# A change to a kernel

A Trainium2 kernel in raw Bass. Each change is traced through the code before it is run; then its result is given, and at the end why.

## The inputs

From the reference program:

~~~python
D_MODEL = 2048
BATCH = 1
SEQ = 256
DEPTH = 1
SSM_GROUP = 16
SSM_WIDTH = D_MODEL // 2
SSM_GROUPS = SSM_WIDTH // SSM_GROUP
SSM_STATE = 64
DT_MIN = 0.001
DT_MAX = 0.1
N_HEADS = 16
QK_NOPE = 128
QK_ROPE = 64
V_HEAD = 128
Q_LORA = 512
KV_LORA = 512
ROPE_THETA = 10000.0
BLOCK_Q = 128
N_BRANCHES = 2
GATE_WIDTH = N_BRANCHES * D_MODEL
IN_WIDTH = SSM_WIDTH + Q_LORA + KV_LORA + QK_ROPE + GATE_WIDTH
D_FF = -(-8 * D_MODEL // (3 * 256)) * 256
DEEPNORM_ALPHA = (2.0 * DEPTH) ** 0.25
DEEPNORM_BETA = (8.0 * DEPTH) ** -0.25
LN_EPS = 1e-5
RMS_EPS = 1e-6
kernel_name = "hybrid_s5_mla_gated_deepnorm"
~~~

The reference program's inputs, by name, type and shape:

~~~text
x: float32 [1, 256, 2048]
positions: int32 [1, 256]
w_in: float32 [1, 2048, 6208]
ssm_lambda_re: float32 [1, 64, 64]
ssm_lambda_im: float32 [1, 64, 64]
ssm_log_dt: float32 [1, 64]
ssm_b_re: float32 [1, 64, 64, 16]
ssm_b_im: float32 [1, 64, 64, 16]
ssm_c_re: float32 [1, 64, 16, 64]
ssm_c_im: float32 [1, 64, 16, 64]
ssm_d: float32 [1, 64, 16]
w_glu: float32 [1, 1024, 4096]
q_norm_g: float32 [1, 512]
w_uq: float32 [1, 512, 3072]
kv_norm_g: float32 [1, 512]
w_ukv: float32 [1, 512, 4096]
w_out: float32 [1, 2048, 2048]
ln1_g: float32 [1, 2048]
ln1_b: float32 [1, 2048]
w_ffn_gate: float32 [1, 2048, 5632]
w_ffn_up: float32 [1, 2048, 5632]
w_ffn_down: float32 [1, 5632, 2048]
ln2_g: float32 [1, 2048]
ln2_b: float32 [1, 2048]
~~~

## The kernel

This version passes the check below. Parts that the changes do not touch are left out, as marked.

~~~python
from contextlib import ExitStack
import numpy as np
import concourse.bass as bass
from concourse import mybir
P = 128
TOK = 256
D = 2048
SSM_W, LORA, ROPE, HEADS = 1024, 512, 64, 16
GROUP, STATE = 16, 64
D_FF = 5632
ALPHA = 2.0 ** 0.25
LN_EPS, RMS_EPS = 1e-5, 1e-6
# ... lines 13 to 20 left out
PAIRS = SSM_W // (2 * GROUP)
# ... lines 22 to 24 left out
PT = PAIRS // HG
# ... lines 26 to 69 left out
class Steps:
    def __init__(self, eng, sem):
        self.eng, self.sem, self.base, self.n = eng, sem, 0, 0
    def __call__(self, ins):
        ins.then_inc(self.sem, 1)
        self.n += 1
    def wait(self):
        self.eng.wait_ge(self.sem, self.base + self.n)
# ... lines 78 to 83 left out
def build(nc, slabs, x, pos, consts, cols, ssm, ssm_b, ssm_c, ln_rows, out):
    with ExitStack() as ctx:
        def sem(name):
            return ctx.enter_context(nc.semaphore(name))
        base = 16512
        def at(name, off, shape, dt=F32):
            return nc.alloc_sbuf_tensor_at(name, shape, dt, offset=off)
# ... lines 91 to 108 left out
        rows = at("rows", a0, [P, 2, D])
        gb = at("gb", a0 + 16384, [P, 2, D])
        o = a0 + 32800
        col = at("col", o, [P, P_N]); o += 192
        a1 = beyond(o, FOLD_AT - 16)
        cT = folded_input("cT", a1, 2 * CT)
        half_way = a1 + 16416
        prod = at("prod", half_way, [P, 4, PT * NC])
        wpad = at("wpad", half_way, [P, 2, PT + 1, HALF])
        cosT = at("cosT", half_way + 8192, [P, PT, NC])
        sinT = at("sinT", half_way + 10240, [P, PT, NC])
        states = at("states", half_way + 12288, [P, 2, PT * NC])
        wtmpC = at("wtmpC", half_way + 8192, [P, 4, STEP * PT * GROUP])
        mixT = at("mixT", beyond(a1, 0), [P, KT, 2, TOK], F32R)
        hT = folded_input("hT", a1, KT)
        a2 = a1 + 32800
        kmat = at("kmat", a2, [P, PT, HALF])
        tmp = at("tmp", a2, [P, 4, TOK])
        a3 = beyond(a2 + 4096, 0)
        act = at("act", a3, [P, FT, 2, TOK], F32R)
        o = a3
        mla = at("mla", o, [P, KT, TOK])
        xrow = at("xrow", o, [P, 2, D]); o += 16384
        gate = at("gate", o, [P, KT, TOK]); o += 16384
        ustage = at("ustage", a3 + 16384, [P, UT, STEP, NC])
        zT = at("zT", o, [P, 10, TOK])
        tmpB = at("tmpB", o, [P, 7, TOK])
        qT = at("qT", o, [P, 4, TOK])
        kT = at("kT", o + 4096, [P, 4, TOK]); o += 10240
        u4 = at("u4", o, [P, PAIRS, NC + 1]); o += PAIRS * (NC + 1) * 4
        d4 = at("d4", o, [P, 4, UT]); o += 128
        yb = at("yb", o, [P, UT, STEP, NC])
        wtmpB = at("wtmpB", o, [P, 4, (STEP - 1) * PT * GROUP])
        turn = at("turn", o, [P, 2, TOK])
        wb = at("wb", o, [P, PT, 2, STATE])
        power = at("power", o + 6144, [P, 2, 6, PAIRS]); o += 8192
        yT = folded_input("yT", beyond(o, FOLD_AT - 16), UT)
        ca = at("ca", o, [P, 2, PT, HALF + GROUP])
# ... lines 147 to 159 stand in the diff
        ehi = at("ehi", early + EARLY * SLAB * 4, [P, EARLY, SLAB], F32R)
        elo = at("elo", early + 2 * EARLY * SLAB * 4, [P, EARLY, SLAB], F32R)
        lnrow = at("lnrow", a1, [P, D], F32R)
        scol = at("scol", a2, [P, 2, P], F32R)
        srow = at("srow", a2 + 1024, [P, 2, P], F32R)
        rdiag = at("rdiag", a2 + 2048, [P, 2, P])
        stats1 = at("stats1", a2 + 3072, [P, 5, 6])
        bpar = at("bpar", a1, [P, 2, PAIRS, GROUP])
        bprod = at("bprod", a1 + 4096, [P, 4, PAIRS * GROUP])
        posi = at("posi", a2, [P, TOK], I32)
        ang = at("ang", a2 + 1024, [P, 3, TOK])
        squares = at("squares", half_way + 8192, [P, 8, TOK])
        sqsum = at("sqsum", a1 + 4096, [P, 2, TOK])
        rinv = at("rinv", a2, [P, 2, TOK])
        ps = ctx.enter_context(nc.psum_tensor("ps", [P, 8, 512], F32))
        GEMM, BU, YP, SC, TP, OP = 0, 2, 4, 5, 6, 7
        SCORE = (SC, YP, SC, BU + 1)
        H_BANK = (2, 3, 4, 5, 6, 7, 1, 0)
        ident = cst[:, C_ID:C_ID + P]
        tvals = cst[:, C_T:C_T + TOK]
        raw_ready = [sem(f"raw_ready{s}") for s in range(RING)]
        hi_ready, lo_dve, slab_used = sem("hi_ready"), sem("lo_dve"), sem("slab_used")
        first_raw, second_raw = sem("first_raw"), sem("second_raw")
        first_hi, first_lo, second_hi, second_lo = (sem(n) for n in ("first_hi", "first_lo", "second_hi", "second_lo"))
        early_ready = [sem(f"early_ready{n}") for n in range(EARLY)]
        early_hi, early_lo, early_used = sem("early_hi"), sem("early_lo"), sem("early_used")
        h_shift, normed_act = sem("h_shift"), sem("normed_act")
        half_done, row_free = sem("half_done"), sem("row_free")
        tile_free = [sem(f"tile_free{b}") for b in range(2)]
        rope_read, glu_a_read = sem("rope_read"), sem("glu_a_read")
        in_x = [sem(f"in_x{n}") for n in range(6)]
        in_ident, in_cst, in_ssm, in_small, in_rows, in_gb = sem("in_ident"), sem("in_cst"), sem("in_ssm"), sem("in_small"), sem("in_rows"), sem("in_gb")
        out_stored = sem("out_stored")
        dve_step, act_step = sem("dve_step"), sem("act_step")
        xt_psum, xt_hi, xt_lo = sem("xt_psum"), sem("xt_hi"), sem("xt_lo")
        ssm_exp, ssm_phase, ssm_trig = sem("ssm_exp"), sem("ssm_phase"), sem("ssm_trig")
        rope_phase, rope_trig = sem("rope_phase"), sem("rope_trig")
        warm_ready, sq_sum = sem("warm_ready"), sem("sq_sum")
        sq_ready, ss_psum, rms_root, c_ready, c_hi, c_lo = (sem(n) for n in (
            "sq_ready", "ss_psum", "rms_root", "c_ready", "c_hi", "c_lo"))
        phase_ready, trig_ready, bu_psum, rotated, states_ready = (
            sem(n) for n in ("phase_ready", "trig_ready", "bu_psum", "rotated", "states_ready"))
        base_zero, u_zero, k_zero, in_u, in_d, in_y = (sem(n) for n in (
            "base_zero", "u_zero", "k_zero", "in_u", "in_d", "in_y"))
        last_u = sem("last_u")
        in_u_po, in_y_po = [sem(f"in_u_po{n}") for n in range(2)], sem("in_y_po")
        b_base, c_base, b_powers, c_powers, wt_psum, wb_ready, k_psum, k_ready, y_psum, y_ready = (sem(n) for n in (
            "b_base", "c_base", "b_powers", "c_powers", "wt_psum", "wb_ready", "k_psum", "k_ready", "y_psum", "y_ready"))
        qk_ready, scores, max_ready, exp_done, prob_ready, pt_psum, pt_copied = (
            sem(n) for n in ("qk_ready", "scores", "max_ready", "exp_done", "prob_ready",
# ... lines 210 to 215 stand in the diff
        var_ready, root_ready, normed, h_psum, h_dve, h_act, h_hi, h_lo, h_rows = (sem(n) for n in (
            "var_ready", "root_ready", "normed", "h_psum", "h_dve", "h_act", "h_hi", "h_lo", "h_rows"))
        ffn_silu, ffn_prod, act_hi, act_lo, out_ready = (sem(n) for n in (
            "ffn_silu", "ffn_prod", "act_hi", "act_lo", "out_ready"))
        out_split, last_half = sem("out_split"), sem("last_half")
        lnrow_hi, lnrow_lo, split_done, s_ready, s_psum, s_copied, diag_ready, x_psum, out_act = (sem(n) for n in (
            "lnrow_hi", "lnrow_lo", "split_done", "s_ready", "s_psum", "s_copied", "diag_ready", "x_psum", "out_act"))
        def half_of(h):
            return slice(HALF * h, HALF * h + HALF)
        def by_parity(a):
            return a.rearrange("p (m a) k -> p m a k", a=2)
        def spread_piece(eng, b, q, g, done, m0=0, m1=UT):
            h = g ^ (q % 2)
            eng.dma_start(u4[HALF * h + GROUP * b:HALF * h + GROUP * b + GROUP, 4 * m0 + q:4 * m1:4, 1:NC + 1],
                          ustage[32 * q + GROUP * g:32 * q + GROUP * g + GROUP, m0:m1, b, :]).then_inc(done, 16)
        def gather_piece(eng, m0, m1, p, done):
            b, q, g = p // 8, p // 2 % 4, p % 2
            h = g ^ (q % 2)
            eng.dma_start(yb[32 * q + GROUP * g:32 * q + GROUP * g + GROUP, m0:m1, b, :],
                          u4[HALF * h + GROUP * b:HALF * h + GROUP * b + GROUP, 4 * m0 + q:4 * m1:4, 1:NC + 1]
                          ).then_inc(done, 16)
        block = ctx.enter_context(nc.Block())
        @block.sync
        def _(sy):
            def load(at_dram, s, done, count):
                sy.wait_ge(done, count)
                sy.dma_start(raw[:, s:s + 1, :], slabs[bass.ds(at_dram, 1)].rearrange("a p n -> p a n")
                             ).then_inc(raw_ready[s], 16)
            def skip(s, done, count):
                sy.wait_ge(done, count)
                sy.sem_inc(raw_ready[s], 16)
            def late(v):
                return lo_dve, v - RING - GLU0 + LO_GLU + 1
            x_v = x.rearrange("(t p) d -> p t d", p=P)
            def load_x(n, c0, c1):
                t = n % 2
                sy.dma_start(xrow[:, t, c0:c1], x_v[:, t, c0:c1]).then_inc(in_x[n], 16)
            def load_half(n, s, h, done):
                cut = slice(h * 512, h * 512 + 512)
                sy.dma_start(raw[:, s:s + 1, cut], slabs[n:n + 1, :, cut].rearrange("a p n -> p a n")).then_inc(done, 16)
# ... lines 256 to 392 left out
        def low_part(eng, unit, v, s, done):
            eng.wait_ge(hi_ready, v + 1)
            unit.tensor_tensor(wlo[:, s, :], raw[:, s, :], whi[:, s, :].bitcast(F32), ALU.subtract
# ... lines 396 to 415 left out
        def _(ac):
            st = Steps(ac, act_step)
            def high(i, start, per, k, hole=(), empty=0):
# ... lines 419 to 429 left out
                nc.scalar.activation(whi[:, s, :], raw[:, s, :], ACT.Copy).then_inc(hi_ready, 1 + empty)
            def round_part(s, c0, c1):
                return nc.scalar.activation(whi[:, s, c0:c1], raw[:, s, c0:c1], ACT.Copy)
# ... lines 433 to 448 left out
            for k in range(8):
                ac.wait_ge(xt_psum, k + 1)
                nc.scalar.activation(xT[:, 2 * k:2 * k + 2, 0, :],
                                     ps[:, 2 + k % 6, :].rearrange("p (a t) -> p a t", a=2), ACT.Copy).then_inc(xt_hi, 1)
# ... lines 453 to 459 left out
            def front_copy(i, e, slot):
                ac.wait_ge(slab_used, FRONT0 + (3 + e if isinstance(i, int) and i == 0 else i * 4 + 2 * e + 2))
                nc.scalar.activation(zT[:, bass.ds(slot, 1), :], ps[:, e:e + 1, 0:TOK], ACT.Copy).then_inc(tile_free[e], 1)
            def u_copy(m):
                e = (m + 1) % 2
                ac.wait_ge(slab_used, FRONT0 + 2 * m + 20)
                nc.scalar.activation(ustage[:, m, :, :].rearrange("p j k -> p k j"),
                                     ps[:, e if m < UT - 1 else YP, 0:TOK].rearrange("p (k j) -> p k j", j=STEP), ACT.Copy
# ... lines 468 to 482 left out
            nc.scalar.activation(sp[:, 5, :], theta[:, 0:PAIRS], ACT.Sin, scale=TWO_PI).then_inc(ssm_trig, 1)
            st(nc.scalar.activation(sp[:, 6, :], theta[:, 0:PAIRS], ACT.Abs))
# ... lines 485 to 519 left out
            for m in range(8):
                ac.wait_ge(c_ready, m + 1)
                nc.scalar.activation(cT[:, m, 0, :], zT[:, m, :], ACT.Copy).then_inc(c_hi, 1)
# ... lines 523 to 537 left out
                    ac.wait_ge(phase_ready, n + 1)
                    nc.scalar.activation(sinT[:], cosT[:], ACT.Sin, scale=TWO_PI).then_inc(trig_ready, 1)
                    return
                ac.wait_ge(trig_ready, n * 3 + 1)
                nc.scalar.activation(cosT[:], cosT[:], ACT.Abs).then_inc(trig_ready, 1)
                ac.wait_ge(trig_ready, n * 3 + 2)
                nc.scalar.activation(cosT[:], cosT[:], ACT.Sin, scale=-TWO_PI,
                                     bias=cst[:, C_HALFPI:C_HALFPI + 1]).then_inc(trig_ready, 1)
            def gelu(m0, m1):
                ac.wait_ge(in_y, 16 * (32 if m0 == 0 else 32 + GATHER_SP))
                if m0:
                    ac.wait_ge(in_y_po, 16 * (32 - GATHER_SP))
                nc.scalar.activation(yb[:, m0:m1], yb[:, m0:m1], ACT.Gelu_apprx_tanh).then_inc(y_act, 1)
            def y_high(m):
                ac.wait_ge(y_act, 1 if m < UT - 2 else 2)
                ac.wait_ge(y_psum, HG)
                nc.scalar.activation(yT[:, m, 0, :].rearrange("p (k j) -> p j k", j=STEP), yb[:, m], ACT.Copy).then_inc(y_hi, 1)
            def head_turn(i, last=False):
                def hp(k):
                    high(i, HEAD0, HEAD_PER, k, (HEAD_HOLE,))
                def latent(k, to, h):
                    if h % 2 == 0:
                        ac.wait_ge(half_done, i * 6 + (k + h // 2 + 1))
                    else:
                        ac.wait_ge(slab_used, i * HEAD_PER + (HEAD0 + k + h // 2 + 1))
                    nc.scalar.activation(to[:, h, :], ps[:, h % 2, 0:TOK], ACT.Copy).then_inc(tile_free[h % 2], 1)
                def exps(h):
                    ac.wait_ge(max_ready, i * 4 + h + 1)
                    nc.scalar.activation(prob[:, 0:P], prob[:, 0:P], ACT.Exp, bias=sm[:, 2:3], scale=SM_SCALE,
                                         accum_out=sm[:, 4:5]).then_inc(exp_done, 1)
                    nc.scalar.activation(prob[:, P:384], prob[:, P:384], ACT.Exp, bias=sm[:, 3:4], scale=SM_SCALE,
                                         accum_out=sm[:, 5:6]).then_inc(exp_done, 1)
                def tanh_gate(g):
                    ac.wait_ge(slab_used, i * HEAD_PER + (HEAD0 + 10 + 2 * g))
                    if g == 4:
                        ac.wait_ge(in_u, 16 * 16)
                        ac.wait_ge(in_u_po[1], 16 * 16)
                    to = mla[:, bass.ds(i * 4 + g, 1), :] if g < 4 else gate[:, bass.ds(i * 4 + g - 4, 1), :]
# ... lines 576 to 582 stand in the diff
                    b_ = bbar[:, :, bass.ds(i * PT, PT), :]
                    nc.scalar.activation(wpad[:, :, 0:PT, HALF - GROUP:HALF], b_, ACT.Copy).then_inc(b_base, 1)
                    nc.scalar.activation(wpad[half_of(1), :, PT:PT + 1, HALF - GROUP:HALF],
                                         bbar[half_of(1), :, bass.ds(i * PT, 1), :], ACT.Copy).then_inc(b_base, 1)
                    nc.scalar.activation(wbase[:, :, :, 0:GROUP], b_, ACT.Copy).then_inc(b_base, 1)
                    nc.scalar.activation(ca[:, :, :, 0:GROUP].rearrange("p c n x -> p n c x"),
                                         cP[:, bass.ds(i * PT, PT), :, :], ACT.Copy).then_inc(c_base, 1)
                def weights_out(g):
                    ac.wait_ge(wt_psum, i * 2 + 2)
                    nc.scalar.activation(wb[:, :, g, :], ps[:, BU + g, :].rearrange("p (n s) -> p n s", n=PT), ACT.Copy
                                         ).then_inc(wb_ready, 1)
                def kernel_out():
                    ac.wait_ge(k_zero, 1)
                    ac.wait_ge(k_psum, i + 1)
                    for a in range(2):
                        for h in range(2):
                            from_ = ps[HALF * h:HALF * h + 32, (YP, SC)[a], 0:256].rearrange("p (m k) -> p m k", k=HALF)
                            for e in range(2):
                                nc.scalar.activation(by_parity(kmat[HALF * h + 32 * e:HALF * h + 32 * e + 32])[:, :, a, 32 * e:HALF],
                                                     from_[:, :, 0:HALF - 32 * e], ACT.Copy).then_inc(k_ready, 1)
                def values_out():
                    for t in range(2):
                        if t == 0:
# ... lines 606 to 612 stand in the diff
                latent(0, qT, 2)
                latent(0, qT, 3)
                base()
                latent(2, kT, 0)
                latent(2, kT, 1)
                hp(6)
                latent(2, kT, 2)
                latent(2, kT, 3)
                hp(7)
                weights_out(0)
                weights_out(1)
                kernel_out()
                hp(8)
                trig(i, 0)
                trig(i, 1)
                hp(9)
                values_out()
                hp(10)
                hp(11)
                for n in range(16):
                    if n % 2 == 1:
                        tanh_gate(n // 2)
                    hp(12 + n)
                    if n % 3 == 0 and n < 12:
                        exps(n // 3)
                    if n % 3 == 2 and n < 12:
                        copy_pt(n // 3)
                    if last and n == 11:
                        gelu(0, UT - 2)
                    if last and n in (11, 12, 13):
                        y_high(2 * (n - 11))
                        y_high(2 * (n - 11) + 1)
            for i in range(HG):
                head_turn(i, i == HG - 1)
            gelu(UT - 2, UT)
            for m in range(UT - 2, UT):
                y_high(m)
            def glu_high(i, k):
# ... lines 651 to 654 left out
            def mix_high(kt, e):
                ac.wait_ge(mix_sum, kt + 1)
                nc.scalar.activation(mixT[:, bass.ds(kt, 1), 0, :], tmpB[:, 4 + e:5 + e, :], ACT.Copy, scale=0.5).then_inc(mix_hi, 1)
# ... lines 658 to 680 left out
            for k in range(RING):
                high(3, OUT0, OUT_PER, k + RING)
                ac.wait_ge(early_ready[k], 16)
                nc.scalar.activation(ehi[:, k, :], eraw[:, k, :], ACT.Copy).then_inc(early_hi, 1)
# ... lines 685 to 700 left out
            for k in range(KT):
# ... lines 702 to 705 left out
                nc.scalar.activation(hT[:, k, 0, :], tmp[:, k % 4, :], ACT.Copy).then_inc(h_hi, 1)
                if k % 4 < 2:
                    scale(k + 2)
            def ffn_turn(i, first):
                for e in range(2):
# ... lines 711 to 722 left out
                    nc.scalar.activation(act[:, bass.ds(i * 2 + e, 1), 0, :], tmp[:, 3:4, :], ACT.Copy).then_inc(act_hi, 1)
# ... lines 724 to 727 left out
            for k in range(4):
                high(0, DOWN0, 4, k + RING)
                half, cut = slice(64 * (k // 2), 64 * (k // 2) + 64), slice(1024 * (k % 2), 1024 * (k % 2) + 1024)
                ac.wait_ge(slab_used, DOWN0)
                nc.scalar.activation(lnrow[half, cut], gb[half, k // 2, cut], ACT.Copy).then_inc(lnrow_hi, 1)
# ... lines 733 to 736 left out
            def s_copy(t, bank):
                ac.wait_ge(s_psum, t + 1)
                nc.scalar.activation(srow[:, t, :], ps[:, bank, 0:P], ACT.Copy).then_inc(s_copied, 1)
            def out_copy(t, n, bank, count):
                ac.wait_ge(x_psum, count)
                nc.scalar.activation(rows[:, t, n * 512:n * 512 + 512], ps[:, bank, :], ACT.Copy).then_inc(out_act, 1)
# ... lines 743 to 752 left out
        def _(pe):
            mm = nc.tensor.matmul
# ... lines 755 to 760 left out
            def fold_tile(bank, s, b, src, kts, first, last, whi=whi, wlo=wlo):
                for n, kt in enumerate(kts):
                    hi = whi[:, s, (b + n) * P:(b + n + 1) * P]
                    lo = wlo[:, s, (b + n) * P:(b + n + 1) * P]
                    mm(ps[:, bank, 0:TOK], hi, src[:, kt, 0, :], start=(first and n == 0), stop=False)
                    mm(ps[:, bank, 0:TOK], hi, src[:, kt, 1, :], start=False, stop=False)
                    ins = mm(ps[:, bank, 0:TOK], lo, src[:, kt, 0, :], start=False,
                             stop=(last and n == len(kts) - 1))
                return ins
            def row_tile(bank, s, t, src, kts, first, last, c0=0, c1=512):
                for n, kt in enumerate(kts):
# ... lines 772 to 774 left out
                    mm(o_, xh, hi, start=(first and n == 0), stop=False)
                    mm(o_, xh, lo, start=False, stop=False)
                    ins = mm(o_, xl, hi, start=False, stop=(last and n == len(kts) - 1))
                return ins
            def warm(n):
                for _ in range(n):
                    mm(ps[:, 1, 0:TOK], prob[:, 0:P], prob[:, P:P + TOK], start=True, stop=True)
# ... lines 782 to 839 left out
            for n in range(2):
                pe.wait_ge(sq_sum, n + 1)
                mm(ps[:, SC + n, 0:TOK], cst[:, C_ONES:C_ONES + P], sqsum[:, n, :], start=True, stop=True).then_inc(ss_psum, 1)
# ... lines 843 to 847 left out
            for i in range(HG):
# ... lines 849 to 873 left out
                def kernels():
# ... lines 875 to 880 left out
                    for m in range(PT // 2):
                        for first, cols_, n_cols in ((0, 0, GROUP), (1, GROUP, 3 * GROUP)):
                            for c in range(2):
                                for a in range(2):
                                    n = 2 * m + a
                                    for g in range(2):
                                        h = g ^ a
                                        weight = wpad[half_of(g), c, n, HALF - 32:HALF] if first else wbase[half_of(g), c, n, :]
                                        ins = mm(ps[HALF * h:HALF * h + 32, (YP, SC)[a], m * HALF + cols_:m * HALF + cols_ + n_cols],
                                                 weight, ca[half_of(g), c, n, 0:n_cols], start=(c == 0), stop=(c == 1))
                    ins.then_inc(k_psum, 1)
                def b_product():
# ... lines 893 to 895 left out
                    for m in range(PT // 2):
                        for c in range(2):
                            for a, g in ((0, 0), (0, 1), (1, 0), (1, 1)):
                                h = g ^ a
                                slot = (m - (1 if a == 0 and g == 1 else 0)) % (PT // 2)
                                ins = mm(ps[half_of(g), BU + a, c * 256 + m * NC:c * 256 + (m + 1) * NC],
# ... lines 902 to 904 left out
                def kernel_part(m, a, start):
                    n = 2 * m + a
                    for h in range(2):
                        ins = mm(ps[half_of(h), (BU, YP)[a], m * NC:(m + 1) * NC], kmat[half_of(h), n, :],
# ... lines 909 to 915 left out
                def y_product():
                    pe.wait_ge(odd_parts, i + 1)
                    pe.wait_ge(states_ready, i * 2 + 2)
                    def state_part(m, a, c):
                        n = 2 * m + a
                        for g in range(2):
                            ins = mm(ps[half_of(g ^ a), (BU, YP)[a], m * NC:(m + 1) * NC], ca[half_of(g), c, n, GROUP:GROUP + HALF],
                                     prod[half_of(g), 2 * c + 1, n * NC:(n + 1) * NC], start=False,
                                     stop=(c == 1 and (a == 0 or m == PT // 2 - 1)))
                        return ins
                    for m in range(PT // 2):
                        kernel_part(m, 0, True)
                        for c in range(2):
                            state_part(m, 0, c)
                            ins = state_part(m, 1, c)
                    ins.then_inc(y_psum, 1)
                score_blocks = ((0, 0, P), (1, P, 2 * P))
                def rotated_part(h, q, c0, n, start, stop):
                    return mm(ps[:, SCORE[h], c0:c0 + n], qr[half_of(h % 2), h // 2, q * P:(q + 1) * P],
                              zT[half_of(h % 2), 8 + h % 2, 0:n], start=start, stop=stop)
                def plain_part(h, q, c0, n, start, stop):
                    return mm(ps[:, SCORE[h], c0:c0 + n], qT[:, h, q * P:(q + 1) * P], kT[:, h, 0:n], start=start, stop=stop)
                def first_scores():
                    for b in range(2):
                        evicted(b, 4)
                    pe.wait_ge(qk_ready, i + 1)
                    pe.wait_ge(k_ready, i * 8 + 8)
                    for q, c0, n in score_blocks:
                        for h in range(2):
                            rotated_part(h, q, c0, n, q == 0, False)
                    for h in range(2):
                        for q, c0, n in score_blocks:
                            ins = plain_part(h, q, c0, n, False, q == 1)
                        ins.then_inc(scores, 1)
                def second_plain():
                    pe.wait_ge(max_ready, i * 4 + 1)
                    pe.wait_ge(rotated, i + 2)
                    for h in range(2, 4):
                        for q, c0, n in score_blocks:
                            plain_part(h, q, c0, n, q == 0, False)
                def second_rotated():
                    for q, c0, n in score_blocks:
                        for h in range(2, 4):
                            ins = rotated_part(h, q, c0, n, False, q == 1)
                            if q == 1:
# ... lines 961 to 979 stand in the diff
                        evicted(g % 2, 4 + g // 2)
                    if n == 0:
                        pe.wait_ge(rope_read, i + 1)
                    head_low(i, 8 + n)
                    ins = fold_tile(g % 2, (8 + n) % RING, 0, xT, range(8 * h, 8 * h + 8), h == 0, h == 1)
                    ins.then_inc(slab_used, 1)
                pe.wait_ge(c_lo, 8)
                latent_tiles(0, 0, 2, 0)
                latent_tiles(1, 1, 2, 0)
                latent_tiles(2, 2, 2, CT)
                latent_tiles(3, 3, 2, CT)
                latent_tiles(4, 4, 2, 0, extra=1)
                weight_turns()
                kernels()
                pe.wait_ge(o_read, i * 4 + 1)
                for h in range(2):
                    head_low(i, 6 + h)
                    for t in range(2):
                        ins = row_tile(TP + t, (6 + h) % RING, t, cT, range(CT + 2 * h, CT + 2 * h + 2), h == 0, h == 1)
                        if h == 1 and t == 0:
                            ins.then_inc(half_done, 1)
                    ins.then_inc(slab_used, 1)
                b_product()
                first_scores()
                for n in range(16):
                    gate_half(n)
                    if n % 3 == 2 and n < 12:
                        turn_probs(n // 3)
                    if n % 3 == 0 and 0 < n < 13:
                        values(n // 3 - 1)
                    if n == 6:
                        second_plain()
                        odd_kernel_parts()
                        second_rotated()
                        y_product()
            for half in (0, 1):
                for e in range(2):
# ... lines 1017 to 1160 left out
            def offset(t, n, bank, scaled):
                pe.wait_ge(s_copied, t + 1)
                cut = slice(n * 512, n * 512 + 512)
                ins = mm(ps[:, bank, :], srow[:, t, :], lnrow[:, cut], start=True, stop=not scaled)
                if scaled:
                    pe.wait_ge(diag_ready, t + 1)
                    ins = mm(ps[:, bank, :], rdiag[:, t, :], rows[:, t, cut], start=False, stop=True)
# ... lines 1168 to 1178 left out
        def _(ve):
# ... lines 1180 to 1184 left out
            def low_of(s, c0, c1):
                return V.tensor_tensor(wlo[:, s, c0:c1], raw[:, s, c0:c1], whi[:, s, c0:c1].bitcast(F32), ALU.subtract)
# ... lines 1187 to 1204 left out
            for k in range(8):
                ve.wait_ge(xt_hi, k + 1)
                V.tensor_tensor(xT[:, 2 * k:2 * k + 2, 1, :], ps[:, 2 + k % 6, :].rearrange("p (a t) -> p a t", a=2),
                                xT[:, 2 * k:2 * k + 2, 0, :].bitcast(F32), ALU.subtract).then_inc(xt_lo, 1)
# ... lines 1209 to 1219 left out
            def s5_angle():
# ... lines 1221 to 1225 left out
                st(V.tensor_scalar(w[1], w[1], MAGIC, None, ALU.subtract)); st.wait()
                V.tensor_tensor(theta[:, 0:PAIRS], w[0], w[1], ALU.subtract).then_inc(ssm_phase, 1)
# ... lines 1228 to 1231 left out
            def s5_coefficient():
# ... lines 1233 to 1243 left out
                st(V.tensor_tensor(w[1], w[4], w[3], ALU.subtract))
                st(V.tensor_tensor(w[0], w[0], w[2], ALU.mult)); st.wait()
                st(V.tensor_tensor(w[1], w[1], w[2], ALU.mult))
            def s5_powers():
# ... lines 1248 to 1255 left out
                st(V.tensor_tensor(bR, t[0], t[1], ALU.subtract))
# ... lines 1257 to 1263 left out
                for n in (0, 4):
                    st(V.tensor_tensor(power[:, 0, n, :], t[0], t[1], ALU.subtract))
                    st(V.tensor_tensor(power[:, 1, n, :], t[2], t[3], ALU.add))
                st(V.tensor_scalar(theta[:], theta[:], float(STEP), None, ALU.mult)); st.wait()
# ... lines 1268 to 1270 left out
                st(V.tensor_scalar(t[3], theta[:], MAGIC, None, ALU.add)); st.wait()
                st(V.tensor_tensor(power[:, 0, 5, :], t[0], t[1], ALU.subtract))
                st(V.tensor_scalar(power[:, 1, 5, :], t[2], 2.0, None, ALU.mult))
                st(V.tensor_scalar(t[3], t[3], MAGIC, None, ALU.subtract)); st.wait()
                st(V.tensor_tensor(theta[:], theta[:], t[3], ALU.subtract))
            def wide(a):
                return a.rearrange("p (n o) -> p n o", o=1).to_broadcast([P, PAIRS, GROUP])
            pr = [bprod[:, n, :].rearrange("p (a b) -> p a b", a=PAIRS) for n in range(4)]
# ... lines 1279 to 1285 left out
            def b_scaled():
                st.wait()
                st(V.tensor_tensor(bbar[:, 0], pr[0], pr[1], ALU.subtract))
                st(V.tensor_tensor(bbar[:, 1], pr[2], pr[3], ALU.add))
                st(V.tensor_scalar(cP[:, :, 1, :], cP[:, :, 1, :], -1.0, None, ALU.mult))
            def rope_angle():
# ... lines 1292 to 1294 left out
                st(V.tensor_scalar(ang[:, 1, :], ang[:, 1, :], MAGIC, None, ALU.subtract)); st.wait()
# ... lines 1296 to 1312 left out
            for n in range(2):
                for r, op in ((0, ALU.subtract), (32, ALU.add)):
# ... lines 1315 to 1336 left out
            for n in range(2):
                for m in range(CT * n, CT * n + CT):
                    ve.wait_ge(c_hi, m + 1)
                    V.tensor_tensor(cT[:, m, 1, :], zT[:, m, :], cT[:, m, 0, :].bitcast(F32), ALU.subtract).then_inc(c_lo, 1)
# ... lines 1341 to 1352 left out
            with ve.Fori(0, HG) as i:
# ... lines 1354 to 1371 left out
                def b_sums():
                    st.wait()
                    t = [of_blocks(wtmpB[:, n, :], STEP - 1) for n in range(4)]
                    for c, (one, two, op) in enumerate(((0, 1, ALU.subtract), (2, 3, ALU.add))):
# ... lines 1376 to 1382 left out
                def c_sums():
                    st.wait()
                    t = [of_blocks(wtmpC[:, n, :], STEP) for n in range(4)]
                    for c, (one, two, op) in enumerate(((0, 1, ALU.add), (3, 2, ALU.subtract))):
                        V.tensor_tensor(ca[:, c, :, GROUP:GROUP + HALF].rearrange("p n (b x) -> p b n x", b=STEP),
                                        t[one], t[two], op).then_inc(c_powers, 1)
                def phases():
                    ve.wait_ge(c_powers, i * 2 + 2)
                    turns = theta[:, bass.ds(i * PT, PT)].rearrange("p (n o) -> p n o", o=1).to_broadcast([P, PT, NC])
# ... lines 1392 to 1394 left out
                    st(V.tensor_scalar(sinT[:], sinT[:], MAGIC, None, ALU.subtract)); st.wait()
                    V.tensor_tensor(cosT[:], cosT[:], sinT[:], ALU.subtract).then_inc(phase_ready, 1)
# ... lines 1397 to 1407 left out
                def combine():
# ... lines 1409 to 1411 left out
                    st(V.tensor_tensor(prod[:, 2], prod[:, 2], prod[:, 3], ALU.subtract))
                def recur(n0, n1):
                    if n0 == 0:
                        st.wait()
                    for n in range(n0, n1):
                        a_ = sp[:, 3, bass.ds(i * PT + n, 1)].to_broadcast([P, NC])
                        part = slice(n * NC, (n + 1) * NC)
                        for c in range(2):
                            st(V.tensor_tensor_scan(prod[:, 2 * c + 1, part], a_, prod[:, 2 * c, part], 0.0, ALU.mult, ALU.add))
                def turn_forward():
# ... lines 1422 to 1428 left out
                    V.tensor_tensor(xR, prod[:, 0], prod[:, 2], ALU.subtract).then_inc(states_ready, 1)
# ... lines 1430 to 1433 left out
                    d_ = d4[:, :, bass.ds(i * 2, 2)].rearrange("p q (m o) -> p m q o", o=1).to_broadcast([P, 2, 4, NC])
                    st(V.tensor_tensor(u_.rearrange("p (m q) k -> p m q k", q=4), u_.rearrange("p (m q) k -> p m q k", q=4),
                                       d_, ALU.mult)); st.wait()
                    y_ = ps[:, BU:YP + 1:2, 0:256].rearrange("p a (m k) -> p m a k", k=NC)
                    V.tensor_tensor(by_parity(u_), by_parity(u_), y_, ALU.add).then_inc(y_ready, 1)
                def softmax_max(h):
                    ve.wait_ge(scores, i * 4 + h + 1)
                    if h % 2:
                        ve.wait_ge(pt_psum, i * 4 + h)
                    V.memset(start[:, 4:5], 0.0)
                    st(V.tensor_tensor_reduce(prob[:, 0:P], ps[:, SCORE[h], 0:P], cst[:, C_MASK + P:C_MASK + 2 * P], 1.0,
                                              NEG, ALU.add, ALU.max, sm[:, 0:1]))
                    st(V.tensor_tensor_reduce(prob[:, P:384], ps[:, SCORE[h], P:384], cst[:, C_MASK:C_MASK + 2 * P], 1.0,
                                              NEG, ALU.add, ALU.max, sm[:, 1:2])); st.wait()
                    V.tensor_scalar(sm[:, 2:4], sm[:, 0:2], -SM_SCALE, None, ALU.mult).then_inc(max_ready, 1)
                def normalise(h):
                    ve.wait_ge(exp_done, i * 8 + 2 * h + 2)
                    st(V.reciprocal(sm[:, 4:6], sm[:, 4:6])); st.wait()
                    st(V.tensor_scalar(prob[:, 0:P], prob[:, 0:P], sm[:, 4:5], None, ALU.mult))
                    V.tensor_scalar(prob[:, P:384], prob[:, P:384], sm[:, 5:6], None, ALU.mult).then_inc(prob_ready, 1)
                def rotate():
                    ve.wait_ge(half_done, i * 6 + 5)
                    ve.wait_ge(slab_used, i * HEAD_PER + (HEAD0 + 5))
                    st.wait()
                    same, cross = of_tiles(states[:, 0]), of_tiles(states[:, 1])
                    st(V.tensor_tensor(same, ps[:, 0:2, 0:TOK], ropecs[:], ALU.mult))
                    st(V.tensor_tensor(cross[:, 0, :], ps[:, 0, 0:TOK], sinr, ALU.mult))
                    V.tensor_tensor(cross[:, 1, :], ps[:, 1, 0:TOK], cosr, ALU.mult).then_inc(rope_read, 1)
                def rotate_sums():
                    same, cross = of_tiles(states[:, 0]), of_tiles(states[:, 1])
                    st.wait()
                    ve.wait_ge(rope_read, i + 1)
                    for h in range(4):
                        r, to = slice(32 * h, 32 * h + 32), 64 * (h % 2)
                        st(V.tensor_tensor(qr[to:to + 32, h // 2, :], same[r, 0, :], same[r, 1, :], ALU.subtract))
                        ins = V.tensor_tensor(qr[to + 32:to + 64, h // 2, :], cross[r, 0, :], cross[r, 1, :], ALU.add)
                        if h < 3:
# ... lines 1471 to 1476 stand in the diff
                    g_ = mla[:, bass.ds(i * 4 + h, 1), :].rearrange("p a t -> p (a t)")
                    V.scalar_tensor_tensor(g_, g_, 1.0, ps[:, OP, 0:TOK], ALU.add, ALU.mult).then_inc(o_read, 1)
                head_low(i, 2)
                b_mult()
                b_sums()
                head_low(i, 3)
                c_mult()
                c_sums()
                head_low(i, 4)
                phases()
                head_low(i, 6)
                rotate()
                head_low(i, 7)
# ... lines 1490 to 1501 stand in the diff
                head_low(i, 13)
                head_low(i, 14)
# ... lines 1504 to 1509 stand in the diff
                softmax_max(2)
                y_out()
                normalise(2)
                head_low(i, 17)
                head_out(1)
# ... lines 1515 to 1525 stand in the diff
                head_low(i, 25)
            st.leave(HG, DVE_HEAD_STEPS)
            for m in range(UT):
                ve.wait_ge(y_hi, m + 1)
                V.tensor_tensor(yT[:, m, 1, :].rearrange("p (k j) -> p j k", j=STEP), yb[:, m],
                                yT[:, m, 0, :].rearrange("p (k j) -> p j k", j=STEP).bitcast(F32), ALU.subtract).then_inc(y_lo, 1)
            def mix(kt, e):
                ve.wait_ge(glu_tanh, kt + 1)
                V.scalar_tensor_tensor(tmpB[:, 2, :], tmpB[:, e, :], 1.0, ps[:, 2 * e, 0:TOK], ALU.add, ALU.mult
                                       ).then_inc(glu_a_read, 1)
                ve.wait_ge(glu_a_read, kt + 1)
                st(V.scalar_tensor_tensor(tmpB[:, 3:4, :], gate[:, bass.ds(kt, 1), :], 1.0, tmpB[:, 2:3, :],
                                          ALU.add, ALU.mult)); st.wait()
                V.scalar_tensor_tensor(tmpB[:, 4 + e:5 + e, :], tmpB[:, 3:4, :], 0.5, mla[:, bass.ds(kt, 1), :],
                                       ALU.mult, ALU.add).then_inc(mix_sum, 1)
            def mix_low(kt, e):
                ve.wait_ge(mix_hi, kt + 1)
                V.scalar_tensor_tensor(mixT[:, bass.ds(kt, 1), 1, :], tmpB[:, 4 + e:5 + e, :], 0.5,
                                       mixT[:, bass.ds(kt, 1), 0, :].bitcast(F32), ALU.mult, ALU.subtract
                                       ).then_inc(mix_lo, 1)
            def late_low(v, s):
                low_part(ve, V, v, s, lo_dve)
            def glu_turn(i, first):
                def glu_low(k):
                    late_low(i * GLU_PER + (GLU0 + k), k % RING)
                if not first:
                    mix(i * 2 - 1, 1)
                glu_low(2)
                if not first:
                    mix_low(i * 2 - 1, 1)
                glu_low(3)
                glu_low(4)
                mix(i * 2, 0)
                glu_low(5)
                mix_low(i * 2, 0)
            st.enter(0, 1)
            glu_turn(0, True)
# ... lines 1563 to 1603 left out
            for k in range(RING):
                out_low(3, k)
                ve.wait_ge(early_hi, k + 1)
                V.tensor_tensor(elo[:, k, :], eraw[:, k, :], ehi[:, k, :].bitcast(F32), ALU.subtract).then_inc(early_lo, 1)
            def normalise_rows(t):
# ... lines 1609 to 1611 left out
                for c0, c1 in ((0, 512), (512, 1024), (1024, 1536), (1536, D)) if t == 0 else ((0, 256), (256, 512), (512, 1024)):
                    r_ = rows[:, t, c0:c1]
                    V.tensor_scalar(r_, r_, moments[:, t, 0:1], rstd[:, t:t + 1], ALU.subtract, ALU.mult
# ... lines 1615 to 1640 left out
            def h_low(k):
                ve.wait_ge(h_hi, k + 1)
                V.tensor_tensor(hT[:, k, 1, :], tmp[:, k % 4, :], hT[:, k, 0, :].bitcast(F32), ALU.subtract).then_inc(h_lo, 1)
# ... lines 1644 to 1651 left out
            def ffn_turn(i, first):
                for e in range(2):
# ... lines 1654 to 1670 left out
                    V.tensor_tensor(act[:, bass.ds(n, 1), 1, :], tmp[:, 3:4, :],
                                    act[:, bass.ds(n, 1), 0, :].bitcast(F32), ALU.subtract).then_inc(act_lo, 1)
                    ve.wait_ge(act_lo, n + 1)
            def h_row(c):
                cut = bass.ds(c * 256, 256)
                r_ = rows[:, :, cut]
                V.tensor_tensor(r_, r_, gb[:, 0:1, cut].to_broadcast([P, 2, 256]), ALU.mult).then_inc(h_rows, 1)
                ve.wait_ge(h_rows, c * 2 + 1)
                V.tensor_tensor(r_, r_, gb[:, 1:2, cut].to_broadcast([P, 2, 256]), ALU.add).then_inc(h_rows, 1)
# ... lines 1680 to 1696 left out
            def lnrow_low(k):
                half, cut = slice(64 * (k // 2) + 32, 64 * (k // 2) + 64), slice(1024 * (k % 2), 1024 * (k % 2) + 1024)
                ve.wait_ge(lnrow_hi, k + 1)
                V.tensor_tensor(lnrow[half, cut], gb[half, k // 2, cut], lnrow[half, cut].bitcast(F32), ALU.subtract
# ... lines 1701 to 1719 left out
            def shift(t):
                st(V.scalar_tensor_tensor(sm[:, t:t + 1], moments[:, t, 0:1], -1.0, rstd[:, t:t + 1], ALU.mult, ALU.mult)); st.wait()
                st(V.tensor_copy(scol[:, t, 0:64:32], sm[:, t:t + 1].to_broadcast([P, 2]))); st.wait()
                V.tensor_tensor(scol[:, t, 1:2], sm[:, t:t + 1], scol[:, t, 0:1].bitcast(F32), ALU.subtract).then_inc(s_ready, 1)
                V.tensor_scalar(rdiag[:, t, :], ident, rstd[:, t:t + 1], None, ALU.mult).then_inc(diag_ready, 1)
            def centred(t, n):
                r_ = rows[:, t, n * 512:n * 512 + 512]
                st(V.scalar_tensor_tensor(r_, r_, moments[:, t, 0:1], gb[:, 0, n * 512:n * 512 + 512], ALU.subtract, ALU.mult))
# ... lines 1728 to 1769 left out
def pack_slabs(w_in, w_uq, w_ukv, w_glu, w_out, w_gate, w_up, w_down):
# ... lines 1771 to 1779 left out
    for g in range(HG):
        hs = slice(4 * g, 4 * g + 4)
# ... lines 1782 to 1810 left out
def kernel(**inputs):
# ... lines 1812 to 1814 left out
    def by_state(v):
        v = v.reshape(PAIRS, P, *v.shape[2:])
        return np.moveaxis(v, 0, 1)
    log_dt = np.broadcast_to(a["ssm_log_dt"][:, None], (2 * PAIRS, STATE))
# ... lines 1819 to 1842 left out
~~~

## The check

Each version is built for the chip and then run in the instruction-level simulator with its race detector on. The run must end, and the outputs must be finite and agree with the reference within bounds. A version can fail by a data race, a semaphore race, a deadlock, NaN or inf, wrong values, a read of memory that it has not written, or a refusal by the build. The simulator fills memory that was never written with NaN and refuses most reads of bytes that still belong to an earlier tile.

## Change 1, to the kernel above

~~~diff
--- before.py
+++ after.py
@@ -147,13 +147,17 @@
         wbase = at("wbase", o + 5120, [P, 2, PT, 2 * GROUP]); o += 8192
         bbar = at("bbar", o, [P, 2, PAIRS, GROUP]); o += 4096
         cP = at("cP", o, [P, PAIRS, 2, GROUP]); o += 4096 + 128
+        theta = at("theta", o - 128 - 4096 - 4096 - 1024, [P, PAIRS])
+        o -= 16
+        probT = at("probT", o, [P, 2, TOK], F32R); o += 2048
         prob = at("prob", o, [P, 384]); o += 1536
-        probT = at("probT", o, [P, 384]); o += 1536
+        probT1 = at("probT1", o, [P, P]); o += 512 + 144
         ropecs = at("ropecs", o, [P, 2, TOK]); o += 2048
         sp = at("ssm_small", o, [P, 12, PAIRS]); o += 1536
-        vT = at("vT", o, [P, 2, 4 * P]); o += 4096
+        vhi = at("vhi", o, [P, 4 * P], F32R); o += 2048
+        v1 = at("v1", o, [P, 4 * P]); o += 2048
         qr = at("qr", o, [P, 2, TOK]); o += 2048
-        theta = at("theta", o, [P, PAIRS]); o += 4 * PAIRS
+        vlo = at("vlo", a2 + 2176, [P, 4 * P], F32R)
         assert o <= a3 + FT * 2 * TOK * 4 <= nc.sbuf_usable_end
         early = a3 + FT * TOK * 8 - 3 * EARLY * SLAB * 4
         eraw = at("eraw", early, [P, EARLY, SLAB])
@@ -210,6 +214,7 @@
                              "pt_psum", "pt_copied"))
         odd_parts = sem("odd_parts")
         o_psum, o_read, v_ready = sem("o_psum"), sem("o_read"), sem("v_ready")
+        v_low, pt_low = sem("v_low"), sem("pt_low")
         y_act, y_hi, y_lo = sem("y_act"), sem("y_hi"), sem("y_lo")
         glu_tanh, mix_sum, mix_hi, mix_lo = (sem(n) for n in (
             "glu_tanh", "mix_sum", "mix_hi", "mix_lo"))
@@ -576,7 +581,8 @@
                     nc.scalar.activation(to, ps[:, g % 2:g % 2 + 1, 0:TOK], ACT.Tanh, scale=0.5).then_inc(tile_free[g % 2], 1)
                 def copy_pt(h):
                     ac.wait_ge(pt_psum, i * 4 + h + 1)
-                    nc.scalar.activation(probT[:], ps[:, TP, 0:384], ACT.Copy).then_inc(pt_copied, 1)
+                    nc.scalar.activation(probT[:, 0, :], ps[:, TP, 0:TOK], ACT.Copy).then_inc(pt_copied, 1)
+                    nc.scalar.activation(probT1[:], ps[:, TP, TOK:384], ACT.Copy).then_inc(pt_copied, 1)
                 def base():
                     ac.wait_ge(y_ready, i + 1)
                     ac.wait_ge(base_zero, 1)
@@ -606,7 +612,7 @@
                             ac.wait_ge(half_done, i * 6 + 6)
                         else:
                             ac.wait_ge(slab_used, i * HEAD_PER + HEAD0 + 8)
-                        nc.scalar.activation(vT[:, t, :], ps[:, TP + t, :], ACT.Copy).then_inc(v_ready, 1)
+                        nc.scalar.activation((vhi, v1)[t][:], ps[:, TP + t, :], ACT.Copy).then_inc(v_ready, 1)
                 latent(0, qT, 0)
                 latent(0, qT, 1)
                 hp(4)
@@ -961,19 +967,22 @@
                                 ins.then_inc(scores, 1)
                 def turn_probs(h):
                     if h == 0:
-                        pe.wait_ge(v_ready, i * 2 + 1)
+                        pe.wait_ge(v_low, i + 1)
                     pe.wait_ge(prob_ready, i * 4 + h + 1)
                     nc.tensor.transpose(ps[:, TP, 0:P], prob[:, 0:P], ident)
                     nc.tensor.transpose(ps[:, TP, P:2 * P], prob[:, P:2 * P], ident)
                     nc.tensor.transpose(ps[:, TP, 2 * P:3 * P], prob[:, 2 * P:3 * P], ident).then_inc(pt_psum, 1)
                 def values(h):
-                    pe.wait_ge(pt_copied, i * 4 + h + 1)
+                    cut = slice(h * P, h * P + P)
+                    pe.wait_ge(pt_copied, i * 8 + 2 * h + 2)
+                    pe.wait_ge(pt_low, i * 4 + h + 1)
                     if h == 0:
                         pe.wait_ge(v_ready, i * 2 + 2)
                     pe.wait_ge(o_read, i * 4 + h + 1)
-                    mm(ps[:, OP, 0:TOK], vT[:, 0, h * P:(h + 1) * P], probT[:, 0:TOK], start=True, stop=False)
-                    mm(ps[:, OP, P:TOK], vT[:, 1, h * P:(h + 1) * P], probT[:, TOK:384], start=False,
-                       stop=True).then_inc(o_psum, 1)
+                    mm(ps[:, OP, 0:TOK], vhi[:, cut], probT[:, 0, :], start=True, stop=False)
+                    mm(ps[:, OP, 0:TOK], vhi[:, cut], probT[:, 1, :], start=False, stop=False)
+                    mm(ps[:, OP, 0:TOK], vlo[:, cut], probT[:, 0, :], start=False, stop=False)
+                    mm(ps[:, OP, P:TOK], v1[:, cut], probT1[:], start=False, stop=True).then_inc(o_psum, 1)
                 def gate_half(n):
                     g, h = n // 2, n % 2
                     if h == 0:
@@ -1471,6 +1480,13 @@
                             st(ins)
                         else:
                             ins.then_inc(qk_ready, 1)
+                def values_low():
+                    ve.wait_ge(v_ready, i * 2 + 1)
+                    V.tensor_tensor(vlo[:], ps[:, TP, :], vhi[:].bitcast(F32), ALU.subtract).then_inc(v_low, 1)
+                def turned_low(h):
+                    ve.wait_ge(pt_copied, i * 8 + 2 * h + 1)
+                    V.tensor_tensor(probT[:, 1, :], ps[:, TP, 0:TOK], probT[:, 0, :].bitcast(F32), ALU.subtract
+                                    ).then_inc(pt_low, 1)
                 def head_out(h):
                     ve.wait_ge(o_psum, i * 4 + h + 1)
                     ve.wait_ge(tile_free[h % 2], i * HEAD_TILES + (FREE0[h % 2] + 5 + h // 2))
@@ -1490,12 +1506,14 @@
                 rotate_sums()
                 head_low(i, 8)
                 head_low(i, 9)
+                values_low()
                 softmax_max(0)
                 head_low(i, 10)
                 turn_back()
                 normalise(0)
                 head_low(i, 11)
                 head_low(i, 12)
+                turned_low(0)
                 combine()
                 recur(0, PT // 2)
                 softmax_max(1)
@@ -1504,6 +1522,7 @@
                 normalise(1)
                 recur(PT // 2, PT)
                 head_low(i, 15)
+                turned_low(1)
                 head_out(0)
                 turn_forward()
                 head_low(i, 16)
@@ -1515,11 +1534,13 @@
                 head_low(i, 18)
                 head_low(i, 19)
                 softmax_max(3)
+                turned_low(2)
                 head_low(i, 20)
                 normalise(3)
                 head_out(2)
                 head_low(i, 21)
                 head_low(i, 22)
+                turned_low(3)
                 head_out(3)
                 head_low(i, 23)
                 head_low(i, 24)
~~~

### Trace

1. Hunks in order.
- Layout: `theta` moves to `o - 128 - 4096 - 4096 - 1024`. `o -= 16`. `probT` becomes F32R `[P,2,TOK]`, with new `probT1`. `vT` splits into `vhi` (F32R) and `v1`. New `vlo` sits at `a2 + 2176`.
- Semaphores: `v_low`, `pt_low`.
- ACT `copy_pt`: two copies from bank TP, so `pt_copied` rises by 2 per head.
- ACT `values_out`: targets `vhi` and `v1`.
- PE `turn_probs`: waits `v_low`. `values`: new counts and four matmuls into OP.
- DVE: `values_low` and `turned_low(h)` defined and placed in the turn.

2. Sizes. HEADS 16 with four heads per group gives HG=4, and PAIRS=32, so PT=8. The u4 pieces (`p // 8` over 32 pieces) give STEP=4, HALF=64, NC=64. From a3: gate ends at 32768, the zT region at 43008, u4 (8320) at 51328, d4 at 51456, and the yb step of 8192 ends at 59648, where `ca` starts. `wbase` region ends 67840, `bbar` 71936, `cP` plus 128 gives 76160. Then -16+2048+1536+(512+144)+2048+1536+2048+2048+2048 = 13952, giving 90112. The assert allows FT*2*TOK*4 = 44*2048 = 90112. Equal, so the assert holds with nothing to spare.

3. Does `theta` hit a neighbour? It starts 1024 below `bbar`, which is ca+7168. `ca` takes 2*8*80*4 = 5120 bytes and `wbase` 2*8*32*4 = 2048 bytes, ending at ca+7168. theta's 128 bytes follow exactly. `power` ends at 6144+1536 = 7680 inside the yb region, below ca. `yT` does cover theta. Its first write is `y_high(0)` in the last turn, behind `ac.wait_ge(y_psum, HG)`. That count needs `states_ready`, which DVE raises after `phases()`, theta's last printed reader. The overlap is ordered.

4. Does `probT`, now 16 bytes lower, touch the tail of `yT`? The helper `folded_input` is left out. If it did touch, only the m=7 tail would be concerned. That is written after the last turn, behind `tanh_gate(7)`, which waits on a PE slab after `values(3)` at n=12. No reader of probT remains, so the exact extent does not decide this.

5. Does `vlo` run into `mla`? `kmat` takes 2048 bytes from a2. vlo covers a2+2176 to a2+4224, while `a3 = beyond(a2 + 4096, 0)`. If a3 were a2+4096, 128 bytes of mla tile 0 would be shared. The body of `beyond` and FOLD_AT are left out. The printed offsets give a partial answer. The pad 144 puts vhi at a3+83968 = 328*256, where a pad of 16 would have sufficed for 128-byte alignment. The original spare 128 after cP fits yT at 96 + 16384 + 32. A modulus of 256 with FOLD_AT 112 makes a2 equal 128 modulo 256 and a3 = a2+4224, exactly vlo's end. This is consistent but not proven, and stays as the layout risk.

6. Earlier users of the vlo bytes: `ang` covers a2+1024..a2+4096, and the printed uses come in the rope setup before the head loop. `tmp` and `rdiag` belong to later phases. Inside the loop only kmat shares the a2 area, below 2048.

7. Bank TP around v. At i=0, ACT copies `ps[:, TP, :]` to vhi and raises v_ready to 1. DVE waits for 1, subtracts from the same bank and raises v_low to 1. ACT's t=1 copy meanwhile reads bank TP+1 = 7, another bank. PE's first transpose into TP waits `v_low, i + 1`, which implies the ACT copy as well. At i=3: v_ready is 7, v_low is 4. Both counts match.

8. Counts for probabilities. Head h raises pt_copied to 8i+2h+1 and then 8i+2h+2. DVE waits for the first, PE for the second. At i=0, h=0: 1 and 2. At i=2, h=1: 19 and 20. At i=3, h=3: 31 and 32. pt_low reaches 4i+h+1, as PE expects. A single engine raises each semaphore, in order.

9. Reuse of probT. `copy_pt(h+1)` waits pt_psum, raised by transposes issued after `values(h)` on PE. The Trainium skill's TensorE page states that MATMULs complete in program order. `values(h)` also waits pt_low, so DVE's read of the high half is over too. vhi is rewritten at i+1 only behind half_done (i+1)*6+6, after every `values` of turn i. vlo is rewritten by DVE after `head_out(3)`, which waits o_psum 4i+4. TP is overwritten only after both readers, through the waits in `values`.

10. Two readers of one bank: after the first copy, DVE reads `ps[:, TP, 0:TOK]` while ACT may still read `ps[:, TP, TOK:384]`. Nothing orders these two. The Trainium skill's PSUM page says ScalarE-read with VectorE-read on one bank × quadrant raises PSUM_COLLISION on the chip. No byte is written, and the columns are disjoint, so an ordinary race rule does not match. Whether the check treats read against read as a bank conflict is not printed. This is a real hardware hazard and the leading candidate for B.

11. Can the added waits deadlock? `turned_low(0)` stands after low 12. It needs ACT's n=2 copy, hence hp(14), whose slot is freed by slab 10 at gate_half(2). Low 10 is done and normalise(0) is done. `turned_low(1)`, after low 15, needs n=5: slab 13, normalise(1) and values(0) with pt_low 1, all earlier. `turned_low(2)`, after softmax_max(3) and low 19, needs n=8: slab 16, normalise(2), and o_read 4i+2 from head_out(0), earlier. `turned_low(3)`, after low 22, needs n=11: slab 19, normalise(3), pt_low 3 and head_out(1), earlier. `values(3)` needs head_out(2), also earlier. No cycle appears.

12. Arithmetic: hi·hi + hi·lo + lo·hi for key tile 0 over 256 columns, then fp32 v1·probT1 on columns 128..255. `start=True` covers all 256 columns first and the last matmul stops. Both operands of each matmul share a dtype. F32R outputs are written by activation and tensor_tensor, the same forms as `xT`. The omitted lo·lo term is small. No `st(...)` call was added, so DVE_HEAD_STEPS stays valid.

13. Weighing: the printed semaphores close every write hazard and the space sum lands exactly. Two places stay open: the read-read share of bank TP and vlo's end against a3. The riskiest new access is DVE's read of TP before PE rewrites it, closed by `pe.wait_ge(pt_low, i * 4 + h + 1)`. The forecast is a pass, with a race as the main alternative.

Verdict before the run: it passes the check (chance of passing: 71 in 100).

### Result

The version was refused by the build.

~~~text
AssertionError: SBUF tensor probT_95 offset=215280 not aligned to 32
  line 1861, in kernel: build(nc, *args, out)
  line 152, in build: probT = at("probT", o, [P, 2, TOK], F32R); o += 2048
  line 90, in at: return nc.alloc_sbuf_tensor_at(name, shape, dt, offset=off)
~~~

## Trying a fix

The message refuses `probT` at byte 215280 because SBUF offsets must be multiples of 32: 32 * 6727 is 215264, which leaves 16. The `cP` line ends at 215296, a multiple of 32, and the added `o -= 16` moves `probT` off it. `probT1` inherits the fault: 3584 bytes after 215280 also leaves 16. So does `prob`, and only the pad of 144 restores the multiple from `ropecs` on. A repair must drop the shift and cut the pad to 128, so that every later offset and the total of 90112 stay.

The number also gives a3 = 215296 - 76160 = 139136, which is 128 modulo 256. Step 5's support for a3 = a2 + 4224 rested on an absolute modulus of 256 and falls. Starting `vlo` at `a2 + 2048`, right after `kmat`, ends it at `a2 + 4096`, which clears `mla` under either reading.

~~~diff
--- before.py
+++ after.py
@@ -149,8 +149,7 @@
         cP = at("cP", o, [P, PAIRS, 2, GROUP]); o += 4096 + 128
         theta = at("theta", o - 128 - 4096 - 4096 - 1024, [P, PAIRS])
-        o -= 16
         probT = at("probT", o, [P, 2, TOK], F32R); o += 2048
         prob = at("prob", o, [P, 384]); o += 1536
-        probT1 = at("probT1", o, [P, P]); o += 512 + 144
+        probT1 = at("probT1", o, [P, P]); o += 512 + 128
         ropecs = at("ropecs", o, [P, 2, TOK]); o += 2048
         sp = at("ssm_small", o, [P, 12, PAIRS]); o += 1536
@@ -158,5 +157,5 @@
         v1 = at("v1", o, [P, 4 * P]); o += 2048
         qr = at("qr", o, [P, 2, TOK]); o += 2048
-        vlo = at("vlo", a2 + 2176, [P, 4 * P], F32R)
+        vlo = at("vlo", a2 + 2048, [P, 4 * P], F32R)
         assert o <= a3 + FT * 2 * TOK * 4 <= nc.sbuf_usable_end
         early = a3 + FT * TOK * 8 - 3 * EARLY * SLAB * 4
~~~

All offsets after `cP` become multiples of 32, and the sum 2048 + 1536 + 512 + 128 equals the old net 4224, so the assert still holds at 90112. `probT` no longer reaches below the `cP` region, and `vlo` sits between `kmat` and a3. The semaphores are untouched. What remains is a fault that the refusal hid: ACT and DVE reading bank TP together, or a numerical or ordering slip. A pass is likely. Chance of passing: 80 in 100.

The patched version failed with a data race.

~~~text
PsumBankConflict: PSUM bank conflict (core 0): DVE READ(ps) and the earlier Activation READ(ps) both use PSUM bank 6, partitions 0-31, and nothing orders them: the earlier instruction is Activation instruction #133 and engine DVE is only synchronized with Activation instructions through #132. Two engines may not access one 2048-byte PSUM bank within the same 32-partition quadrant at the same time, reads included and whether or not their bytes overlap (here partitions 0-127 on Activation and 0-127 on DVE): the bank is one single-ported RAM per partition and the hardware does not arbitrate. On trn2 the NEFF runs to completion and NRT reports TRAINIUM_NC_ERROR_TYPE_PSUM_COLLISION (NRT_EXEC_COMPLETED_WITH_ERR, code 1004), a colliding read can return corrupted data and a colliding Activation or DVE write is mostly dropped; measured for every pairing of a PE write, an Activation read or write and a DVE read or write in one block, clean across quadrants and across banks. Order the two with a semaphore wait, or put them on different banks. (neuron-cc's scheduler fences such pairs, in a pass 
~~~

### A second try, on top of the first

The run shows that the first cause was right and the refusal is gone; the hazard of step 10, which it hid, now shows. DVE and Activation both read bank 6 (`TP`), and DVE is synchronized only through Activation instruction #132, one short of #133. `copy_pt(h)` reads the bank twice: columns 0 to 255 raise `pt_copied` to 8i + 2h + 1, columns 256 to 383 raise it to 8i + 2h + 2. `turned_low(h)` waits for only the first count, so its own read of `ps[:, TP, 0:TOK]` may meet the second copy. Disjoint columns do not help. The message is cut after that.

The repair is to wait for both copies. `values_low` needs no change: the other `values_out` copy reads bank 7. The next transposes already wait behind both readers through `values(h)`.

~~~diff
--- before.py
+++ after.py
@@ -1484,5 +1484,5 @@
                     V.tensor_tensor(vlo[:], ps[:, TP, :], vhi[:].bitcast(F32), ALU.subtract).then_inc(v_low, 1)
                 def turned_low(h):
-                    ve.wait_ge(pt_copied, i * 8 + 2 * h + 1)
+                    ve.wait_ge(pt_copied, i * 8 + 2 * h + 2)
                     V.tensor_tensor(probT[:, 1, :], ps[:, TP, 0:TOK], probT[:, 0, :].bitcast(F32), ALU.subtract
                                     ).then_inc(pt_low, 1)
~~~

With the count 8i + 2h + 2, DVE starts after both Activation reads of bank 6, and at i = 3, h = 3 the count is 32, the total raised. The second copy follows the first on ACT with no wait between them, so no cycle can arise. Further increments need transposes that come after `values(h)`, which waits `pt_low`. A later fault in left-out code or a numerical bound remains possible, but a pass is likely. Chance of passing: 88 in 100.

The patched version passed the check.

The patched version passes, so the alignment and bank faults are cured for the check; it was not run on a chip. DVE gives up its overlap with the second `copy_pt` read, and `probT` its 16-byte shift. The `vlo` move was never tested alone, so the runs do not show that `vlo` overlapped `mla` before it. That the new place clears `mla` rests on `beyond` returning no less than `a2 + 4096`, and its body is left out. The first try's "A repair must drop the shift" is too strong: a shift of 32 with a pad of 160 would also align every tensor and keep the total. "`probT` no longer reaches below the `cP` region" is wrong: 215280 lay inside that line's spare 128 bytes, above `cP`'s data.

## Why change 1 failed

Two rules decide, each known from its message. An SBUF tensor's offset must be a multiple of 32; before the change every printed step from `a3` on was one, so `prob` stood aligned. Two engines may not use one PSUM bank in one quadrant unordered, reads included; before the change `copy_pt` made one read of the turned probabilities and DVE made none, so ACT had no rival reader there.

On a chip. The build refuses this version, so no program exists and nothing reaches a chip.

The trace in hindsight. Step 2 went wrong. It carried `-16+2048+1536+(512+144)` through to the space limit and checked only the sum, assuming any start offset was legal. Step 4 then named `probT`, "now 16 bytes lower", and looked only for overlap. The 16 bytes are counted from the end of the `cP` line; against its old place after `prob`, `probT` starts 1552 bytes lower. Step 5 even spoke of 128-byte alignment for `vhi` but never asked it of `probT`.

Step 5's residues do not hold for absolute offsets, since `a3` at 139136 leaves 128 modulo 256. But `base = 16512` also leaves 128, so the residues could hold counted from `base`, and `a3 = a2+4224` is not refuted; the body of `beyond` is not printed. The runs do not show whether `vlo` at `a2 + 2176` was a fault.

Step 10 rightly found that nothing orders the DVE read of bank TP with the second ACT copy, and the second run reported that pair. Step 13 still forecast a pass, leaving open whether the check objects to two reads. It does. Step 13 also took DVE's read before PE rewrites the bank for the riskiest new access; that one is ordered, and the same read against ACT's second copy was not. Step 8 had the counts at hand: the second one covers both copies.

To carry over. When a change shifts a running SBUF offset, take the start of every tensor placed from it modulo 32, as well as the final total. When it adds a reader of a PSUM bank, see that it is ordered, before or after, against every access by another engine to the same bank and quadrant, reads included.
